# A change to a kernel

A Trainium2 kernel in raw Bass. Each change is traced through the code before it is run; then its result is given, and at the end why.

## The inputs

From the reference program:

~~~python
D_MODEL = 2048
BATCH = 1
SEQ = 256
DEPTH = 2
N_A_LAYERS = DEPTH // 2
N_B_LAYERS = DEPTH - N_A_LAYERS
S5_WIDTH = D_MODEL
S5_GROUP = 16
S5_GROUPS = S5_WIDTH // S5_GROUP
S5_STATE = 64
DT_MIN = 1e-3
DT_MAX = 1e-1
FOX_HEAD_DIM = 128
FOX_HEADS = D_MODEL // FOX_HEAD_DIM
FOX_WIDTH = FOX_HEADS * FOX_HEAD_DIM
Q_BLOCK = 128
RMS_EPS = 1e-6
NEG_INF = -1e30
F32 = jnp.float32
CHUNK = 64
EPS = 1e-6
NEG_INF_2 = -1e30
ROPE_BASE = 10000.0
RET_HEADS = 8
RET_DK = 128
RET_DV = 256
RET_QK_W = RET_HEADS * RET_DK
RET_V_W = RET_HEADS * RET_DV
MLA_HEADS = 16
MLA_Q_RANK = 512
MLA_KV_RANK = 512
MLA_NOPE = 128
MLA_ROPE = 64
MLA_DV = 128
MLA_V_W = MLA_HEADS * MLA_DV
N_BRANCH = 2
IN_SPLITS = (RET_QK_W, RET_QK_W, RET_V_W, RET_V_W, MLA_Q_RANK, MLA_KV_RANK, MLA_ROPE, MLA_V_W, N_BRANCH * D_MODEL)
D_IN = 2 * RET_QK_W + 2 * RET_V_W + MLA_Q_RANK + MLA_KV_RANK + MLA_ROPE + MLA_V_W + N_BRANCH * D_MODEL
_drawn_inputs = setup_inputs
def setup_inputs(seed=0):
    out = dict(first_inputs(seed))
    for name, value in second_inputs(seed + 1).items():
        if name != "x":
            out[name + "_2"] = value
    return out
def setup_inputs(seed=0):
    import zlib
    import numpy as np
    out = dict(_drawn_inputs(seed))
    spreads = {}
    factors = {'s5_a_re': 8.0,
     's5_b_glu': 8.0,
     'kv_norm': 3.648,
     'b_mod_2': 8.0,
     'g_norm_2': 8.0,
     'g_cq_2': 8.0,
     'g_ckv_2': 8.0,
     'w_uq_2': 5.787,
     'g_final_2': 2.82}
    for name, (base, spread) in spreads.items():
        noise = np.random.default_rng([zlib.crc32(name.encode()), seed]).standard_normal(out[name].shape)
        drawn = base * np.exp(spread * noise) if base else spread * noise
        out[name] = __import__('jax').numpy.asarray(drawn.astype(out[name].dtype))
    for name, factor in factors.items():
        out[name] = (out[name] * factor).astype(out[name].dtype)
    return out
~~~

## The kernel

This version passes the check below. Parts that the changes do not touch are left out, as marked.

~~~python
from contextlib import ExitStack
import math
import numpy as np
import concourse.bass as bass
from concourse import mybir
F32 = mybir.dt.float32
F32R = mybir.dt.float32r
I32 = mybir.dt.int32
ALU = mybir.AluOpType
ACT = mybir.ActivationFunctionType
AXX = mybir.AxisListType.X
P = 128
T = 256
D = 2048
KT = D // P
# ... lines 16 to 19 left out
TB = 64
NTB = T // TB
# ... lines 22 to 28 left out
MODW = 1024
MOD_STEPS = KT
# ... lines 31 to 49 left out
JOBS, NBLOCKS = plan()
MOD_JOBS = [(None, n) for n in ("glu", "s5out", "k", "v", "q", "foxz")] + \
# ... lines 52 to 54 left out
VEC_AT = {n: KT * i for i, n in enumerate(VECS)}
# ... lines 56 to 66 left out
GELU_IN, GELU_CUBE = math.sqrt(2 / math.pi), 0.044715
NORMS = [("pre0", 4, D), ("post0", KT, D), ("mid", 4, D), ("post1", KT, D), ("pre_l0", 4, D), ("cq0", 1, 512), ("ckv0", 1, 512),
         ("pre_l1", KT, D), ("cq1", 1, 512), ("ckv1", 1, 512), ("final", KT, D)]
SPLITS = [("pre0", 4), ("gelu", 4), ("s5gated", 4), ("kv", 4), ("pre1", 4), ("foxgated", 4)] + \
         [(f"{n}{l}", g) for l in range(2) for n, g in
          (("pre_l", 4), ("cq", 1), ("ckv", 1), ("mlagated", 4), ("retgated", 4), ("merged", 4))]
def running(pairs):
    out, n = {}, 0
    for name, k in pairs:
        out[name] = n
        n += k
    return out
# ... lines 79 to 85 stand in the diff
ROPE_L = 8 + 1 + 2 * MLA_G
def hybrid_program(nc, x_t, wstream, modstream, vecs, s5_adt, s5_b, s5_c, fox_bf, positions,
                   eye, rope_inv, rope_swap, masks, decay, out, stop=None):
    K = 1024
    BASE, TOP = 16512, 229344
    nblocks = NBLOCKS if stop is None else STOP_BLOCKS[stop]
    with ExitStack() as ctx:
        used = [BASE]
        def at(name, shape, dt, off):
            assert off + 4 * int(np.prod(shape[1:])) <= TOP, (name, off)
            return nc.alloc_sbuf_tensor_at(name, shape, dt, offset=off)
# ... lines 97 to 101 left out
        o_h, o_xs = take(16 * K), take(32 * K)
        o_raw, o_hi, o_lo = take(RAW * 8 * K), take(SPL * 8 * K), take(SPL * 8 * K)
        o_mod, o_macc = take(2 * 4 * K), take(4 * K)
        o_w = [take(16 * K) for _ in range(3)]
        o_cr, o_stg = take(16 * K), take(8 * K)
        h = at("h", [P, KT, T], F32, o_h)
        xs = at("xs", [P, KT, 2, T], F32R, o_xs)
        raw = [at(f"raw{i}", [P, BW], F32, o_raw + i * 8 * K) for i in range(RAW)]
        whi = [at(f"whi{i}", [P, BW], F32R, o_hi + i * 8 * K) for i in range(SPL)]
        wlo = [at(f"wlo{i}", [P, BW], F32R, o_lo + i * 8 * K) for i in range(SPL)]
        modw = [at(f"modw{i}", [P, MODW], F32, o_mod + i * 4 * K) for i in range(2)]
        modacc = at("modacc", [P, MODW], F32, o_macc)
        w1, w2, w3 = (at(f"w{i + 1}", [P, KT, T], F32, o_w[i]) for i in range(3))
# ... lines 115 to 119 left out
        trig = at("trig", [P, 2, 2, T], F32, take(4 * K))
        acctmp = at("acctmp", [P, 2, T], F32, take(2 * K))
        vec = at("vec", [P, NVEC], F32, take(4 * NVEC))
        modv = [at(f"modv{l}", [P, 48], F32, take(192)) for l in range(2)]
        cact = at("cact", [P, KT], F32, take(64))
        gsc = at("gsc", [P, KT], F32, take(64))
        rstd = at("rstd", [P, T], F32, take(K))
        krope = at("krope", [P, T], F32, take(K))
# ... lines 128 to 130 left out
        state = [at(f"state{i}", [P, 2, PAIRS, TB], F32, o) for i, o in enumerate((o_hi, o_xs))]
        s5bd = [at(f"s5bd{i}", [P, PAIRS, 2 * GC], F32, o_xs + i * 8 * K) for i in range(2)]
        s5tmp = [at(f"s5tmp{i}", [P, PAIRS, GC], F32, o_xs + 16 * K + i * 4 * K) for i in range(2)]
        s5braw = at("s5braw", [P, 2, PAIRS, GC], F32, o_w[0])
        s5craw = at("s5craw", [P, 2, PAIRS, GC], F32, o_w[0] + 8 * K)
        bt = [at(f"bt{i}", [P, KT, P], F32, o_w[2] + i * 8 * K) for i in range(2)]
        ct = [at(f"ct{i}", [P, PAIRS, 2 * GC], F32, o_cr + i * 8 * K) for i in range(2)]
        adt = at("adt", [P, 3, PAIRS], F32, o_xs + 24 * K)
        sm = [at(f"sm{i}", [P, PAIRS], F32, o_xs + 25 * K + i * 256) for i in range(12)]
        abar_same = at("abar_same", [P, 2, PAIRS], F32, o_mod)
        abar_cross = at("abar_cross", [P, 2, PAIRS], F32, o_mod + 512)
        hsame = at("hsame", [P, 2, PAIRS], F32, o_mod + K)
# ... lines 143 to 148 stand in the diff
        smx = at("smx", [P, 2, 384], F32, o_stg)
        ptx = at("ptx", [P, 2, 384], F32, o_stg + 3 * K)
        vtx = at("vtx", [P, 2, T], F32, o_stg + 6 * K)
        rvt = at("rvt", [P, 2, 2, T], F32, o_stg + 3 * K)
        cqr = at("cqr", [P, 4, T], F32, o_cr)
        ckr = at("ckr", [P, 4, T], F32, o_cr + 4 * K)
        cqs = at("cqs", [P, 4, 2, T], F32R, o_h)
        cks = at("cks", [P, 4, 2, T], F32R, o_h + 8 * K)
        qkv_b = at("qkv_b", [P, 12, T], F32, o_cr)
        stg_tiles = at("stg_tiles", [P, 8, T], F32, o_stg)
        zsig = at("zsig", [P, 4, T], F32, o_cr + 6 * K)
        angs = [at(f"angs{i}", [P, T], F32, o_stg + i * K) for i in range(4)]
        posi = at("posi", [P, T], I32, o_stg + 7 * K)
# ... lines 162 to 166 left out
        def sem(name):
            if name not in sems:
                sems[name] = ctx.enter_context(nc.semaphore(name))
            return sems[name]
        raw_loaded = [sem(f"raw_loaded{i}") for i in range(RAW)]
        mod_loaded = [sem(f"mod_loaded{i}") for i in range(2)]
        (w_hi_done, w_lo_done, acc_done, acc_low_copied, acc_summed, mod_acc, mod_reduced, mod_added,
         x_staged, x_hi_done, x_lo_done, sq_done, sq_used, ms_ready, ms_rooted, rstd_ready, params_loaded,
         s5_loaded, rope_swapped, rope_done) = map(sem, (
             "w_hi_done", "w_lo_done", "acc_done", "acc_low_copied", "acc_summed", "mod_acc", "mod_reduced",
             "mod_added", "x_staged", "x_hi_done", "x_lo_done", "sq_done", "sq_used", "ms_ready", "ms_rooted",
# ... lines 178 to 182 left out
        def tile(buf, i):
            if isinstance(i, int):
                return buf[:, i, :]
            return buf[:, bass.ds(i, 1), :].rearrange("p a t -> p (a t)")
        def group(buf):
            return lambda g: buf[:, 4 * g:4 * g + 4, :]
        def vcol(name):
            return lambda i: vec[:, VEC_AT[name] + i:VEC_AT[name] + i + 1]
        def stg_half(g):
            return stg[:, g % 2, :, :]
        def head_tile(g, t):
            if g % 2 == 0:
                return w1[:, t, :]
            return qkv_b[:, t, :] if t < 12 else w1[:, t + 2, :]
        def linked(eng, name):
            s, n = sem(name), [0]
            def link(ins):
                n[0] += 1
                ins.then_inc(s, 1)
                eng.wait_ge(s, n[0])
            return link
        def blocks_of(eng, key, block, side=None, fresh=False):
            b0, _, nb, _ = JOBS[key]
# ... lines 206 to 216 left out
            with eng.Fori(1 if first else 0, nb // 4 - final) as i:
# ... lines 218 to 222 left out
        def tiles_of(key, j, s):
            b0, t0, nb, per = JOBS[key]
            if per == 1:
                return [(j + t0, s + t0, j, 0)]
            before = sum(per[:s])
            return [(t0 + before + q, t0 + before + q, before + q, q) for q in range(per[s])]
        def split_ahead(key, j):
            b0, _, nb, _ = JOBS[key]
# ... lines 231 to 236 stand in the diff
        def _(sp):
            sp.dma_start(h[:, :, :], x_t).then_inc(sem("x_loaded"), 16)
            for dst, src in ((vec[:, :], vecs), (ident[:, :], eye), (swaps[:, :, :], rope_swap), (invf[:, :], rope_inv),
                             (bfv[:, :], fox_bf)):
                sp.dma_start(dst, src).then_inc(params_loaded, 16)
            for dst, src in ((adt[:, :, :], s5_adt), (s5braw[:, :, :, :], s5_b), (s5craw[:, :, :, :], s5_c)):
                sp.dma_start(dst, src).then_inc(s5_loaded, 16)
            for n in range(RAW):
                sp.dma_start(raw[n][:, :], wstream[n]).then_inc(raw_loaded[n], 16)
            whole = nblocks // RAW
            with sp.Fori(1, whole) as i:
                for s in range(RAW):
                    sp.wait_ge(w_lo_done, i * RAW + (s - RAW + 1))
                    sp.dma_start(raw[s][:, :], wstream[bass.ds(i * RAW + s, 1), :, :].rearrange("a p n -> (a p) n")
                                 ).then_inc(raw_loaded[s], 16)
            for n in range(whole * RAW, nblocks):
                sp.wait_ge(w_lo_done, n - RAW + 1)
                sp.dma_start(raw[n % RAW][:, :], wstream[n]).then_inc(raw_loaded[n % RAW], 16)
            if stop is None:
                sp.wait_ge(sem("result_ready"), 1)
                sp.dma_start(out, w1[:, :, :]).then_inc(sem("result_stored"), 16)
                sp.wait_ge(sem("result_stored"), 16)
        @block.gpsimd
        def _(pool):
            pool.memset(part[:, :], 1.0 / 256).then_inc(sem("ones_set"), 1)
            pool.memset(ones_1[:, :], 1.0).then_inc(sem("ones_set"), 1)
            if stop == "uz":
                return
            pool.wait_ge(acc_summed, JOBS[(None, "glu")][1])
# ... lines 266 to 272 stand in the diff
            def load(m, s):
                src = modstream[m] if isinstance(m, int) else modstream[bass.ds(m, 1), :, :].rearrange("a p n -> (a p) n")
                pool.dma_start(modw[s][:, :], src).then_inc(mod_loaded[s], 16)
            nchunks = len(MOD_JOBS) if stop is None else STOP_CHUNKS[stop]
            for c in range(nchunks):
                if c == 0:
                    load(0, 0)
                    load(1, 1)
                with pool.Fori(1 if c == 0 else 0, MOD_STEPS // 2) as i:
                    for s in range(2):
                        pool.wait_ge(mod_acc, i * 2 + (s + (MOD_STEPS + 1) * c))
                        load(i * 2 + (s + MOD_STEPS * c), s)
        @block.scalar
        def _(act):
# ... lines 287 to 291 left out
            def project(key, side=None):
                b0 = JOBS[key][0]
                def one(j, s):
                    for t, par, _, _ in tiles_of(key, j, s):
# ... lines 296 to 302 left out
            def square_tile(name, buf, ready, n0):
                def side(j):
# ... lines 305 to 307 left out
                    act.activation(stg_tiles[:, j % 8, :], buf[:, j, :], ACT.Square).then_inc(sq_done, 1)
                return side
            def squares(name, src, staging):
                for g in range(NSQUARES[name]):
                    if g >= 2:
                        act.wait_ge(sq_used, SQ_BEFORE[name] + g - 1)
                    act.activation(staging(g), src(g), ACT.Square).then_inc(sq_done, 1)
# ... lines 315 to 317 left out
            def split_x(name, src, dst, tiles):
                if tiles:
                    act.wait_ge(acc_done, tiles)
                for g in range(SPLIT_GROUPS[name]):
                    if name in STAGED_BEFORE:
                        act.wait_ge(x_staged, STAGED_BEFORE[name] + g + 1)
# ... lines 324 to 328 left out
            def attend_slot(a0, k, heads):
                if k + 1 < heads:
                    i, a = k + 1, a0 + k + 1
                    act.wait_ge(sem("att_max"), a + 1)
                    for n, (lo, hi) in enumerate(((0, 128), (128, 384))):
# ... lines 334 to 351 left out
            act.activation(cact[:, :], vec[:, VEC_AT["c"]:VEC_AT["c"] + KT], ACT.Sigmoid).then_inc(sem("c_sigmoid"), 1)
# ... lines 353 to 362 left out
            squares("pre0", group(h), stg_half)
            root("pre0")
            act.wait_ge(sem("b_turned"), 8)
            split_x("pre0", stg_half, xs, 0)
            if stop == "norm0":
                return
            project((None, "u"))
            project((None, "z"))
# ... lines 371 to 376 stand in the diff
                if b:
                    act.wait_ge(sem("s5_scanned"), 4 * TB * (b - 1) + 4)
                for c in range(16):
                    half, r, j = c // 8, c // 4 % 2, c % 4
# ... lines 381 to 386 stand in the diff
                split_hi(32, 32)
# ... lines 388 to 402 stand in the diff
            act.wait_ge(sem("y_done"), 4 * NTB)
            act.dma_start(mask[:, :, :], masks).then_inc(sem("masks_loaded"), 16)
            project((None, "glu"))
            act.wait_ge(acc_summed, JOBS[(None, "s5out")][1])
            for i in range(KT):
                last = act.activation(w3[:, i, :], w3[:, i, :], ACT.Sigmoid, bias=vcol("b_glu")(i))
                if i % 4 == 3:
                    last.then_inc(sem("glu_gate"), 1)
            for g in range(4):
                if g >= 2:
                    act.wait_ge(x_staged, STAGED_BEFORE["s5gated"] + g - 1)
                act.activation(stg_half(g), group(w2)(g), ACT.Sigmoid).then_inc(sem("z_gate"), 1)
            split_x("s5gated", group(w1), xs, JOBS[(None, "s5out")][1])
            project((None, "s5out"), side=square_tile("post0", w3, acc_summed, JOBS[(None, "s5out")][1]))
            root("post0")
            for g in range(4):
# ... lines 419 to 421 left out
                act.activation(stg_half(g), group(h)(g), ACT.Square).then_inc(sq_done, 1)
            root("mid")
            split_x("kv", stg_half, xs, JOBS[(None, "k")][1])
# ... lines 425 to 429 left out
            split_x("pre1", stg_half, xs, JOBS[(None, "q")][1])
            def forget(j):
                if j == 0:
                    act.wait_ge(sem("forget_in"), 1)
                    link(act.activation(fcum[0:FOX_H, 1, :], fcum[0:FOX_H, 0, :], ACT.Abs))
                    act.activation(fcum[0:FOX_H, 1, :], fcum[0:FOX_H, 1, :], ACT.Exp, scale=-1.0).then_inc(sem("forget_exp"), 1)
# ... lines 436 to 440 left out
            for g in range(4):
                act.activation(group(w3)(g), group(w3)(g), ACT.Copy, scale=FOX_SCALE).then_inc(sem("q_scaled"), 1)
            attend_slot(0, -1, FOX_H)
            def z_gate(g):
# ... lines 445 to 447 left out
                act.activation(zsig[:, :, :], group(w1)(g), ACT.Sigmoid).then_inc(sem("silu_gate"), 1)
# ... lines 449 to 456 left out
            for g in range(4):
                act.wait_ge(sem("silu_used"), g + 1)
                act.activation(xs[:, 4 * g:4 * g + 4, 0, :], group(w3)(g), ACT.Copy).then_inc(x_hi_done, 1)
            project((None, "foxout"), side=square_tile("post1", w1, acc_summed, JOBS[(None, "foxout")][1]))
# ... lines 461 to 463 left out
            for l in range(2):
                silu0, gates0 = 4 + 8 * l, 8 * l
                if l == 0:
# ... lines 467 to 473 left out
                    squares("pre_l0", group(h), stg_half)
# ... lines 475 to 477 left out
                split_x(f"pre_l{l}", stg_half, xs, JOBS[(l, "rq")][1])
# ... lines 479 to 490 left out
                def norm_side(j):
                    g = j // 4
                    if j % 4 == 0:
                        act.wait_ge(sem("gn_centred"), 4 * l + g + 1)
                        act.activation(stg_half(0), group(w2)(g), ACT.Square).then_inc(sem("gn_squared"), 1)
# ... lines 496 to 498 left out
                    if j % 4 == 2:
                        act.activation(group(w3)(g), group(w3)(g), ACT.Sigmoid).then_inc(sem("ga_gate"), 1)
                    if j == 15:
                        act.wait_ge(sem("ga_gate"), 4 * l + 4)
                        act.dma_start(away["ga_gate"], w3[:, :, :]).then_inc(sem("ga_away"), 16)
                act.wait_ge(acc_summed, JOBS[(l, "rg")][1])
                project((l, "rg"), side=norm_side)
                def silu_side(j):
# ... lines 507 to 511 left out
                    act.activation(stg_half(j), group(w1)(j), ACT.Sigmoid).then_inc(sem("silu_gate"), 1)
                project((l, "cq"), side=silu_side)
                def cq_side(j):
                    if j == 0:
                        act.wait_ge(sem("silu_used"), silu0 + 4)
                        act.dma_start(away["gated_retention"], w2[:, :, :]).then_inc(sem("gated_away"), 16)
                    if j == 1:
                        squares(f"cq{l}", lambda g: cqr[:, :, :], lambda g: stg_half(0))
# ... lines 520 to 525 left out
                def mg_side(j):
                    if j == 0:
                        squares(f"ckv{l}", lambda g: ckr[:, :, :], lambda g: stg_half(0))
# ... lines 529 to 531 left out
                    if j % 4 == 3:
# ... lines 533 to 536 left out
                        act.activation(stg_half(g), group(w2)(g), ACT.Sigmoid).then_inc(sem("silu_gate"), 1)
# ... lines 538 to 546 left out
                for g in range(4):
                    act.wait_ge(sem("att_stored"), a0 + 4 * g + 4)
                    act.activation(xs[:, 4 * g:4 * g + 4, 0, :], group(w2)(g), ACT.Copy).then_inc(x_hi_done, 1)
                def back_side(j):
                    if j < 4:
                        act.activation(group(w3)(j), group(w3)(j), ACT.Sigmoid).then_inc(sem("gb_gate"), 1)
                    if j == 0:
                        act.wait_ge(sem("gated_away"), 16 * (l + 1))
                        act.wait_ge(x_lo_done, SPLIT_BEFORE[f"mlagated{l}"] + 4)
                        act.dma_start(w2[:, :, :], away["gated_retention"]).then_inc(sem("gated_back"), 16)
# ... lines 557 to 560 left out
                split_x(f"retgated{l}", group(w2), xs, JOBS[(l, "retproj")][1])
                def ga_side(j):
                    if j == 4:
                        act.wait_ge(sem("mla_weighed"), 4 * (l + 1))
                        act.dma_start(w3[:, :, :], away["ga_gate"]).then_inc(sem("ga_back"), 16)
                project((l, "retproj"), side=ga_side)
                split_x(f"merged{l}", group(w1), xs, JOBS[(l, "out")][1])
# ... lines 568 to 574 left out
        def _(dve):
            link = linked(dve, "dve_step")
            def split_lo(n, s):
                dve.wait_ge(w_hi_done, n + 1)
                dve.tensor_tensor(out=wlo[s % SPL][:, :], in0=raw[s % RAW][:, :], in1=whi[s % SPL][:, :].bitcast(F32),
                                  op=ALU.subtract).then_inc(w_lo_done, 1)
            def project(key, dest, rows=P, side=None):
                b0 = JOBS[key][0]
                mod = MOD_JOBS.index(key) if key in MOD_JOBS else None
                if mod is not None:
                    if mod:
# ... lines 586 to 603 stand in the diff
                    l, c = divmod(mod, MOD_CHUNKS)
                    b = VEC_AT[f"b_mod{l}"] + 8 * c
                    dve.tensor_tensor(out=modv[l][:, 8 * c:8 * c + 8], in0=bank[5][:, 0:8], in1=vec[:, b:b + 8],
                                      op=ALU.add).then_inc(mod_added, 1)
                    dve.wait_ge(mod_added, mod + 1)
            def rms(name):
                dve.wait_ge(sq_used, SQ_BEFORE[name] + NSQUARES[name])
                dve.tensor_scalar(rstd[:, :], bank[0][:, 0:T], 256 / OVER[name], EPS, ALU.mult, ALU.add
# ... lines 612 to 620 left out
            def norm_split(name, src, scale, shift=None, staged=stg_half, dst=xs):
                n, g0 = SPLIT_GROUPS[name], SPLIT_BEFORE[name]
                for g in range(n + 1):
                    if g < n:
                        if g >= 2:
                            dve.wait_ge(x_lo_done, g0 + g - 1)
                        for k in range(4):
                            ins = dve.scalar_tensor_tensor(out=staged(g)[:, k, :], in0=src[:, 4 * g + k, :], scalar=scale(4 * g + k),
                                                           in1=rstd[:, :], op0=ALU.mult, op1=ALU.mult)
                            if shift is not None:
                                ins.then_inc(sem("norm_scaled"), 1)
                                normed[0] += 1
                        if shift is not None:
                            for k in range(4):
                                dve.wait_ge(sem("norm_scaled"), normed[0] - 3 + k)
                                ins = dve.tensor_scalar(staged(g)[:, k, :], staged(g)[:, k, :], shift(4 * g + k), None, ALU.add)
                        ins.then_inc(x_staged, 1)
                    if g >= 1:
                        split_x(name, staged, dst, g - 1)
            def add_normed(src, scale, total):
                for i in range(KT):
                    dve.scalar_tensor_tensor(out=src[:, i, :], in0=src[:, i, :], scalar=scale(i), in1=rstd[:, :],
                                             op0=ALU.mult, op1=ALU.mult).then_inc(sem("post_scaled"), 1)
                for g in range(4):
                    dve.wait_ge(sem("post_scaled"), KT * total + 4 * g + 4)
                    dve.tensor_tensor(out=group(h)(g), in0=group(h)(g), in1=group(src)(g), op=ALU.add
                                      ).then_inc(sem("residual"), 1)
                dve.wait_ge(sem("residual"), 4 * total + 4)
            def reduce_angle(dst, src, k, quarter):
                link(dve.tensor_scalar(k, src, 1 / (2 * math.pi), 0.25 if quarter else 0.0, ALU.mult, ALU.add))
                link(dve.tensor_scalar(k, k, MAGIC, None, ALU.add))
                link(dve.tensor_scalar(k, k, MAGIC, None, ALU.subtract))
                link(dve.scalar_tensor_tensor(out=dst, in0=k, scalar=-TWO_PI_1, in1=src, op0=ALU.mult, op1=ALU.add))
                link(dve.scalar_tensor_tensor(out=dst, in0=k, scalar=-TWO_PI_2, in1=dst, op0=ALU.mult, op1=ALU.add))
                link(dve.scalar_tensor_tensor(out=dst, in0=k, scalar=-TWO_PI_3, in1=dst, op0=ALU.mult, op1=ALU.add))
                if quarter:
                    link(dve.tensor_scalar(dst, dst, math.pi / 2, None, ALU.add))
                return dve.tensor_scalar(dst, dst, PI, -PI, ALU.min, ALU.max)
            def tt(out_, a, b, op):
                return dve.tensor_tensor(out=out_, in0=a, in1=b, op=op)
            def rope(u, swapped, x, tmp, kind, n):
# ... lines 662 to 665 left out
                tt(x, x, tmp, ALU.add).then_inc(rope_done, 1)
            def attend_slot(a0, k, heads, scale, kind, finish):
                if k + 1 < heads:
# ... lines 669 to 672 left out
                    link(dve.scalar_tensor_tensor(out=smx[:, i % 2, :], in0=bank[i % 2][:, 0:384], scalar=scale,
                                                  in1=mask[:, kind, :], op0=ALU.mult, op1=ALU.add))
# ... lines 675 to 709 left out
            link(tt(S[7], S[7], S[8], ALU.add))
# ... lines 711 to 713 left out
            link(tt(S[8], S[8], S[9], ALU.add))
# ... lines 715 to 721 left out
            for r, (x, y, op) in enumerate(((0, 1, ALU.subtract), (1, 0, ALU.add))):
# ... lines 723 to 733 left out
            tt(cact[:, :], cact[:, :], vec[:, VEC_AT["c"]:VEC_AT["c"] + KT], ALU.mult).then_inc(sem("cact_ready"), 1)
            if stop == "prep":
                return
            split_lo(0, 0)
            split_lo(1, 1)
            rms("pre0")
            norm_split("pre0", h, vcol("norm_pre0"))
            if stop == "norm0":
                return
            project((None, "u"), lambda j: tile(w1, j))
            project((None, "z"), lambda j: tile(w2, j))
# ... lines 745 to 754 stand in the diff
                    if n0:
                        dve.wait_ge(scanned, n0)
                    tt(hsame[:, :, :], abar_same[:, :, :], prev, ALU.mult).then_inc(scanned, 1)
                    tt(hcross[:, :, :], abar_cross[:, :, :], prev[:, ::-1, :], ALU.mult).then_inc(scanned, 1)
                    dve.wait_ge(scanned, n0 + 1)
                    tt(hsame[:, :, :], hsame[:, :, :], now, ALU.add).then_inc(scanned, 1)
                    dve.wait_ge(scanned, n0 + 3)
                    tt(now, hsame[:, :, :], hcross[:, :, :], ALU.add).then_inc(scanned, 1)
            def y_out(b):
                if b:
                    dve.wait_ge(sem("s5_out"), 2 * b)
                ub = w1[:, :, b * TB:(b + 1) * TB]
                tt(ytmp[:, :, :], ub, over(vec[:, VEC_AT["s5_d"]:VEC_AT["s5_d"] + KT], TB), ALU.mult).then_inc(sem("y_skip"), 1)
                dve.wait_ge(sem("y_skip"), b + 1)
                dve.wait_ge(sem("y_done"), 4 * (b + 1))
                for half in range(2):
                    ks = slice(8 * half, 8 * half + 8)
# ... lines 772 to 797 stand in the diff
            dve.wait_ge(sem("cact_ready"), 1)
            project((None, "glu"), lambda j: tile(w3, j))
            for g in range(4):
                dve.wait_ge(sem("glu_gate"), g + 1)
                link(tt(group(w1)(g), group(w1)(g), group(w3)(g), ALU.mult))
                link(tt(group(w1)(g), group(w1)(g), group(w2)(g), ALU.mult))
                dve.wait_ge(sem("z_gate"), g + 1)
                tt(group(w1)(g), group(w1)(g), stg_half(g), ALU.mult).then_inc(x_staged, 1)
            for g in range(4):
                dve.wait_ge(x_staged, STAGED_BEFORE["s5gated"] + g + 1)
                split_x("s5gated", group(w1), xs, g)
            project((None, "s5out"), lambda j: tile(w3, j))
            rms("post0")
            add_normed(w3, vcol("norm_post0"), 0)
# ... lines 812 to 817 left out
            project((None, "k"), lambda j: tile(w1, j))
            project((None, "v"), lambda j: tile(w2, j))
            project((None, "f"), lambda j: krope[0:FOX_H, :], rows=FOX_H)
            F = [fcum[0:FOX_H, i, :] for i in range(5)]
            def forget(j):
                if j == 0:
                    dve.tensor_scalar(F[0], krope[0:FOX_H, :], bfv[:, :], None, ALU.add).then_inc(sem("forget_in"), 1)
                    dve.wait_ge(sem("forget_exp"), 1)
                    dve.tensor_scalar(F[1], F[1], 1.0, None, ALU.add).then_inc(sem("forget_1p"), 1)
                if j == 1:
# ... lines 828 to 830 left out
                    link(dve.tensor_tensor_scan(out=F[2], data0=F[3], data1=F[0], initial=0.0, op0=ALU.mult, op1=ALU.add))
                    dve.tensor_scalar(F[4], F[2], -1.0, None, ALU.mult).then_inc(sem("cum_ready"), 1)
            norm_split("pre1", h, vcol("norm_pre1"))
            project((None, "q"), lambda j: tile(w3, j), side=forget)
# ... lines 835 to 839 left out
            def fox_slot(k):
                attend_slot(0, k, FOX_H, 1.0, 0, lambda i, o: dve.tensor_copy(w3[:, i, :], o))
            def z_mul(g):
                dve.wait_ge(sem("att_stored"), 4 * g + 4)
                silu_mul(0, g, group(w1)(g), zsig[:, :, :], group(w3)(g))
# ... lines 845 to 849 left out
            project((None, "foxz"), lambda j: tile(w1, j), side=fox_side)
# ... lines 851 to 853 left out
            for g in range(4):
                dve.wait_ge(sem("silu_used"), g + 1)
                split_x("foxgated", group(w3), xs, g)
            project((None, "foxout"), lambda j: tile(w1, j))
            rms("post1")
            add_normed(w1, vcol("norm_post1"), 1)
            if stop == "fox":
                return
            for l in range(2):
# ... lines 863 to 871 left out
                link(dve.tensor_scalar(gsc[:, :], mv[:, KT:2 * KT], 1.0, None, ALU.add))
# ... lines 873 to 875 left out
                project((l, "rq"), lambda j: tile(w1, j))
                project((l, "rk"), lambda j: tile(w1, j + RET_H))
                def rope_side(j):
                    if j == 1:
                        dve.wait_ge(sem("trig_ready"), 2)
                    if j % 2:
                        u = j // 2
                        rope(ROPE_L * l + u, bank[u % 4][:, :], w1[:, 2 * u:2 * u + 2, :], stg[:, u % 2, 0:2, :], 0, 2)
                project((l, "rv"), lambda j: tile(w2, j), side=rope_side)
                def ret_side(j):
# ... lines 886 to 898 left out
                    if i >= 0:
                        dve.wait_ge(sem("ret_out"), RET_H * l + i + 1)
                        dve.tensor_copy(w2[:, 2 * i:2 * i + 2, :], bank[4 + i % 2][:, :].rearrange("p (a t) -> p a t", a=2)
                                        ).then_inc(sem("ret_stored"), 1)
                project((l, "ga"), lambda j: tile(w3, j), side=ret_side)
                pair = lambda ap: ap.rearrange("p (a b) t -> p a b t", a=2)
                vst = stg[:, 1, 0:2, :]
                def norm_side(j):
                    g = j // 4
                    n = 4 * l + g + 1
                    if j % 4 == 0:
                        dve.wait_ge(sem("gn_mean"), n)
                        mean = bank[0][:, :].rearrange("p (a b t) -> p a b t", a=2, b=1).to_broadcast([P, 2, 2, T])
                        tt(pair(group(w2)(g)), pair(group(w2)(g)), mean, ALU.subtract).then_inc(sem("gn_centred"), 1)
                    if j % 4 == 1:
                        dve.wait_ge(sem("gn_var"), n)
                        dve.tensor_scalar(vst, bank[1][:, :].rearrange("p (a t) -> p a t", a=2), EPS, None, ALU.add
                                          ).then_inc(sem("gn_eps"), 1)
                    if j % 4 == 2:
# ... lines 918 to 920 left out
                        tt(pair(group(w2)(g)), pair(group(w2)(g)), vb, ALU.mult).then_inc(sem("gn_normed"), 1)
                project((l, "rg"), lambda j: tile(w1, j), side=norm_side)
                dve.wait_ge(sem("gn_normed"), 4 * l + 4)
                project((l, "cq"), lambda j: tile(cqr, j),
                        side=lambda j: silu_mul(silu0, j, group(w1)(j), stg_half(j), group(w2)(j)))
# ... lines 926 to 930 left out
                def mg_side(j):
# ... lines 932 to 936 left out
                    if j % 4 == 3:
                        g = j // 4
                        dve.wait_ge(sem("silu_gate"), silu0 + 4 + g + 1)
                        tt(group(w2)(g), group(w2)(g), stg_half(g), ALU.mult).then_inc(sem("silu_used"), 1)
                dve.wait_ge(sem("gated_away"), 16 * (l + 1))
                project((l, "mg"), lambda j: tile(w2, j), side=mg_side)
                dve.wait_ge(sem("silu_used"), silu0 + 8)
                a0 = FOX_H + MLA_H * l
                def mla_slot(k):
                    attend_slot(a0, k, MLA_H, MLA_SCALE, 1, lambda i, o: tt(w2[:, i, :], w2[:, i, :], o, ALU.mult))
                for g in range(MLA_G):
# ... lines 948 to 956 left out
                    project((l, f"gb{g}"), lambda j: w3[:, HG * g + j, :], side=lambda j: mla_slot(HG * g + j - 1))
# ... lines 958 to 960 left out
                for g in range(4):
                    split_x(f"mlagated{l}", group(w2), xs, g)
                project((l, "mlaproj"), lambda j: tile(w1, j))
                dve.wait_ge(sem("gated_back"), 16 * (l + 1))
                for g in range(4):
                    split_x(f"retgated{l}", group(w2), xs, g)
                dve.wait_ge(acc_summed, JOBS[(l, "retproj")][1])
                def merge_side(j):
                    if j < 4:
                        dve.wait_ge(sem("gb_gate"), 4 * l + j + 1)
                        tt(group(w1)(j), group(w1)(j), group(w3)(j), ALU.mult).then_inc(sem("mla_weighed"), 1)
# ... lines 972 to 974 left out
                    if j >= 8:
# ... lines 976 to 978 left out
                        link(tt(two(w3), two(w3), two(w2), ALU.mult))
                        ins = tt(two(w1), two(w1), two(w3), ALU.add)
                        if j % 2:
                            ins.then_inc(x_staged, 1)
                        else:
                            ins.then_inc(sem("merged_half"), 1)
                project((l, "retproj"), lambda j: tile(w2, j), side=merge_side)
                for g in range(4):
                    dve.wait_ge(sem("merged_half"), 4 * l + g + 1)
                    dve.wait_ge(x_staged, STAGED_BEFORE[f"merged{l}"] + g + 1)
                    split_x(f"merged{l}", group(w1), xs, g)
                dve.wait_ge(sem("residual_back"), 16 * (l + 1))
                def residual_side(j):
                    dve.wait_ge(acc_summed, JOBS[(l, "out")][1] + j + 1)
                    dve.scalar_tensor_tensor(out=h[:, j, :], in0=w2[:, j, :], scalar=mv[:, 2 * KT + j:2 * KT + j + 1],
                                             in1=h[:, j, :], op0=ALU.mult, op1=ALU.add).then_inc(sem("h_updated"), 1)
                project((l, "out"), lambda j: tile(w2, j), side=residual_side)
# ... lines 996 to 1000 left out
            for i in range(KT):
                last = dve.scalar_tensor_tensor(out=w1[:, i, :], in0=h[:, i, :], scalar=vcol("g_final")(i), in1=rstd[:, :],
# ... lines 1003 to 1005 left out
        def _(pe):
            def project(key, x_split, fresh=None, cols=P, kts=KT, side=None, before_mod=None):
                b0 = JOBS[key][0]
                def one(j, s):
                    pe.wait_ge(w_lo_done, j + (b0 + 1))
                    w = (b0 + s) % SPL
                    for t, par, _, q in tiles_of(key, j, s):
                        if positive(j, t - 1):
                            pe.wait_ge(acc_summed, t - 1)
                        for k in range(kts):
                            if fresh and isinstance(j, int) and j == 0 and q == 0 and k % 4 == 0:
# ... lines 1017 to 1024 left out
                if key in MOD_JOBS:
                    mod = MOD_JOBS.index(key)
                    pe.wait_ge(mod_acc, (MOD_STEPS + 1) * (mod + 1))
                    if before_mod:
                        pe.wait_ge(*before_mod)
                    for j in range(MODW // P):
                        mm = pe.matmul(bank[5][:, j:j + 1], modacc[:, j * P:(j + 1) * P], ones_1[:, :], start=True, stop=True)
# ... lines 1032 to 1087 left out
            rms("pre0", stg_half)
# ... lines 1089 to 1092 left out
            if stop == "uz":
                return
            def inputs(b):
                pe.wait_ge(sem("u_sliced"), b + 1)
                for c in range(16):
# ... lines 1098 to 1101 left out
                    for k in range(8):
                        for q in range(4):
                            mm = pe.matmul(bank[j][32 * q:32 * q + 32, k * TB:(k + 1) * TB], bt[r][rows, 8 * half + k, 32 * q:32 * q + 32],
                                           uslice[b % 2][rows, 8 * half + k, :], start=True, stop=True)
                            if k == 7:
                                mm.then_inc(sem("bu_done"), 1)
            def outputs(b):
                pe.wait_ge(sem("s5_scanned"), 4 * TB * (b + 1))
                if b >= 2:
                    pe.wait_ge(sem("s5_out"), 2 * (b - 1))
                for k in range(KT):
                    for r in range(2):
                        for j in range(4):
                            mm = pe.matmul(ybank[b % 2][k // 8][32 * j:32 * j + 32, k % 8 * TB:(k % 8 + 1) * TB],
# ... lines 1116 to 1120 left out
            for b in range(NTB + 1):
                if b < NTB:
# ... lines 1123 to 1125 left out
            if stop == "scan":
                return
            if stop == "gelu":
                return
            project((None, "glu"), xs, fresh="gelu")
# ... lines 1131 to 1133 left out
            rms("mid", stg_half)
# ... lines 1135 to 1142 left out
            def fox_scores(i, b):
                sel = ident[:, i:i + 1]
                for n, (lo, m) in enumerate(((0, P), (P, T))):
                    o = b[:, lo:lo + m]
                    pe.matmul(o, w3[:, i, n * P:(n + 1) * P], w1[:, i, 0:m], start=True, stop=False)
# ... lines 1148 to 1151 left out
            fox_slot = lambda k: attend_slot(0, k, FOX_H, fox_scores, lambda i: w2[:, i, :])
# ... lines 1153 to 1157 left out
            project((None, "foxout"), xs, fresh="foxgated", side=sum_side("post1"))
# ... lines 1159 to 1161 left out
            for l in range(2):
                if l == 0:
                    pe.wait_ge(ms_ready, NORM_NO["pre_l0"])
                    rms("pre_l0", stg_half)
                project((l, "rq"), xs, fresh=f"pre_l{l}")
                project((l, "rk"), xs)
                def rope_side(j):
                    if j % 2:
# ... lines 1170 to 1174 left out
                        rope(bank[u % 4][:, :], w1[:, 2 * u:2 * u + 2, :], 0)
                project((l, "rv"), xs, side=rope_side)
                def ret_score(i):
# ... lines 1178 to 1180 left out
                    q, k, b = w1[:, i, :], w1[:, RET_H + i, :], bank[i % 2]
# ... lines 1182 to 1185 left out
                    for m in range(2):
                        for e in range(2):
                            mm = pe.transpose(bank[2 + i % 2][:, m * T + e * P:m * T + (e + 1) * P],
                                              w2[:, 2 * i + e, m * P:(m + 1) * P], ident[:, :])
# ... lines 1190 to 1215 left out
                def norm_side(j):
                    g = j // 4
                    if j % 4 == 0:
                        pe.wait_ge(sem("ret_stored"), RET_H * (l + 1))
                        src, b, done = group(w2)(g), bank[0], sem("gn_mean")
                    elif j % 4 == 1:
                        pe.wait_ge(sem("gn_squared"), 4 * l + g + 1)
                        src, b, done = stg_half(0), bank[1], sem("gn_var")
# ... lines 1224 to 1232 left out
                project((l, "ckv"), xs, side=lambda j: rms(f"cq{l}", lambda g: stg_half(0)) if j == 2 else None)
                project((l, "kr"), xs)
                def mg_side(j):
                    if j == 1:
                        rms(f"ckv{l}", lambda g: stg_half(0))
# ... lines 1238 to 1242 left out
                def mla_scores(i, b):
# ... lines 1244 to 1248 left out
                    for n, (lo, w) in enumerate(((0, P), (P, T))):
# ... lines 1250 to 1265 left out
                    project((l, f"gb{g}"), xs, side=lambda j: mla_slot(HG * g + j - 1))
                for k in range(MLA_H - 1, MLA_H + 2):
                    mla_slot(k)
                project((l, "mlaproj"), xs, fresh=f"mlagated{l}", before_mod=(sem("att_stored"), a0 + MLA_H))
                project((l, "retproj"), xs, fresh=f"retgated{l}")
                nxt = "pre_l1" if l == 0 else "final"
                project((l, "out"), xs, fresh=f"merged{l}", side=sum_side(nxt))
                sum_tile(nxt, KT - 1)
# ... lines 1274 to 1279 stand in the diff
               "layer1": _end((1, "out"))}
STOP_CHUNKS = {"s5": 2, "fox": 6, "layer0": 12, "layer1": 12}
_INS = ["x_t", "wstream", "modstream", "vecs", "s5_adt", "s5_b", "s5_c", "fox_bf", "positions",
        "eye", "rope_inv", "rope_swap", "masks", "decay"]
def shape_constants():
    out = {"eye": np.eye(P, dtype=np.float32)}
    inv = np.zeros((P, 2), np.float32)
    p = np.arange(P)
    for j, dim in enumerate((128, 64)):
# ... lines 1289 to 1293 left out
    for j, dim in enumerate((128, 64)):
# ... lines 1295 to 1302 left out
    for j, seen in enumerate((k <= q, k // 64 <= q // 64)):
# ... lines 1304 to 1380 left out
~~~

## The check

Each version is built for the chip and then run in the instruction-level simulator with its race detector on. The run must end, and the outputs must be finite and agree with the reference within bounds. A version can fail by a data race, a semaphore race, a deadlock, NaN or inf, wrong values, a read of memory that it has not written, or a refusal by the build. The simulator fills memory that was never written with NaN and refuses most reads of bytes that still belong to an earlier tile.

## Change 1, to the kernel above

~~~diff
--- before.py
+++ after.py
@@ -79,7 +79,7 @@
 NORM_NO = {n: i for i, (n, _, _) in enumerate(NORMS)}
 SQ_BEFORE = running([(n, k) for n, k, _ in NORMS])
 SPLIT_BEFORE = running(SPLITS)
-STAGED_BEFORE = running([(n, g) for n, g in SPLITS if n[:-1] not in ("mlagated", "retgated") and n != "foxgated"])
+STAGED_BEFORE = running([(n, g) for n, g in SPLITS if n[:-1] not in ("mlagated", "retgated") and n not in ("gelu", "foxgated")])
 NSQUARES = {n: k for n, k, _ in NORMS}
 OVER = {n: f for n, _, f in NORMS}
 SPLIT_GROUPS = dict(SPLITS)
@@ -143,6 +143,7 @@
         hcross = at("hcross", [P, 2, PAIRS], F32, o_mod + K + 512)
         uslice = [at(f"uslice{i}", [P, KT, TB], F32, o_stg + i * 4 * K) for i in range(2)]
         ytmp = at("ytmp", [P, KT, TB], F32, o_mod + 2 * K)
+        gtmp = at("gtmp", [P, KT, TB], F32, o_mod + 6 * K)
         mask = at("mask", [P, 2, 384], F32, o_cr + 12 * K)
         dmat = at("dmat", [P, RET_H, 384], F32, o_cr)
         fcum = at("fcum", [P, 5, T], F32, o_cr)
@@ -231,6 +232,17 @@
             return not isinstance(j, int) or (b0 + j + SPL < nblocks and not (key == (None, "z") and j >= nb - SPL))
         def positive(j, n):
             return not isinstance(n, int) or n > 0
+        def y_of(b):
+            return w1[:, :, b * TB:(b + 1) * TB]
+        def gelu(eng, b):
+            eng.wait_ge(sem("gelu_squared"), b + 1)
+            eng.tensor_scalar(gtmp[:, :, :], gtmp[:, :, :], GELU_CUBE, 1.0, ALU.mult, ALU.add).then_inc(sem("gelu_cubic"), 1)
+            eng.wait_ge(sem("gelu_cubic"), b + 1)
+            eng.tensor_tensor(out=gtmp[:, :, :], in0=gtmp[:, :, :], in1=y_of(b), op=ALU.mult).then_inc(sem("gelu_arg"), 1)
+            eng.wait_ge(sem("gelu_tanh"), b + 1)
+            eng.tensor_scalar(gtmp[:, :, :], gtmp[:, :, :], 0.5, 0.5, ALU.mult, ALU.add).then_inc(sem("gelu_share"), 1)
+            eng.wait_ge(sem("gelu_share"), b + 1)
+            eng.tensor_tensor(out=y_of(b), in0=gtmp[:, :, :], in1=y_of(b), op=ALU.mult).then_inc(sem("gelu_done"), 1)
         engines = ctx.enter_context(ExitStack())
         block = engines.enter_context(nc.Block())
         @block.sync
@@ -266,7 +278,9 @@
             for b in range(NTB):
                 if b >= 2:
                     pool.wait_ge(sem("bu_done"), 64 * (b - 1))
-                pool.tensor_copy(uslice[b % 2][:, :, :], w1[:, :, b * TB:(b + 1) * TB]).then_inc(sem("u_sliced"), 1)
+                pool.tensor_copy(uslice[b % 2][:, :, :], y_of(b)).then_inc(sem("u_sliced"), 1)
+            for b in range(NTB - 1):
+                gelu(pool, b)
             if stop in ("scan", "gelu"):
                 return
             pool.wait_ge(sem("s5_out"), 2 * NTB)
@@ -371,6 +385,13 @@
             if stop == "uz":
                 return
             act.wait_ge(acc_done, 32)
+            def gelu_act(b):
+                act.wait_ge(sem("s5_out"), 2 * (b + 1))
+                if b:
+                    act.wait_ge(sem("gelu_done"), b)
+                act.activation(gtmp[:, :, :], y_of(b), ACT.Square).then_inc(sem("gelu_squared"), 1)
+                act.wait_ge(sem("gelu_arg"), b + 1)
+                act.activation(gtmp[:, :, :], gtmp[:, :, :], ACT.Tanh, scale=GELU_IN).then_inc(sem("gelu_tanh"), 1)
             for b in range(NTB):
                 if b >= 2:
                     act.wait_ge(sem("y_done"), 4 * (b - 1))
@@ -381,6 +402,9 @@
                     act.wait_ge(sem("bu_done"), 4 * (b * 16 + c + 1))
                     act.activation(state[b % 2][:, r, :, :].rearrange("q (k j) t -> q j k t", j=4)[:, j, 8 * half:8 * half + 8, :],
                                    bank[j][:, :].rearrange("q (k t) -> q k t", t=TB), ACT.Copy).then_inc(sem("bu_copied"), 1)
+                if b >= 2:
+                    gelu_act(b - 2)
+            gelu_act(NTB - 2)
             act.wait_ge(sem("y_done"), 4 * (NTB - 1))
             act.wait_ge(sem("s5_scanned"), 4 * TB * (NTB - 1) + 4)
             if nblocks > 32:
@@ -388,15 +412,8 @@
                 split_hi(33, 33)
             if stop == "scan":
                 return
-            act.wait_ge(sem("s5_out"), 2 * NTB)
-            for g in range(5):
-                if g < 4:
-                    if g >= 2:
-                        act.wait_ge(x_staged, STAGED_BEFORE["gelu"] + g - 1)
-                    act.activation(stg_half(g), group(w1)(g), ACT.Square).then_inc(sem("gelu_squared"), 1)
-                if g >= 1:
-                    act.wait_ge(sem("gelu_arg"), g)
-                    act.activation(stg_half(g - 1), stg_half(g - 1), ACT.Tanh, scale=GELU_IN).then_inc(sem("gelu_tanh"), 1)
+            gelu_act(NTB - 1)
+            act.wait_ge(sem("gelu_done"), NTB)
             split_x("gelu", group(w1), xs, 32)
             if stop == "gelu":
                 return
@@ -586,18 +603,18 @@
                         dve.wait_ge(mod_reduced, mod)
                     dve.memset(modacc[:, :], 0.0).then_inc(mod_acc, 1)
                 def one(j, s):
+                    if mod is not None:
+                        dve.wait_ge(mod_loaded[s % 2], j * 8 + (8 * (mod * MOD_STEPS - s % 2) + 16))
+                        dve.wait_ge(mod_acc, j + (1 + (MOD_STEPS + 1) * mod))
+                        dve.scalar_tensor_tensor(out=modacc[:, :], in0=modw[s % 2][:, :],
+                                                 scalar=cact[:, bass.ds(j, 1)] if not isinstance(j, int) else cact[:, j:j + 1],
+                                                 in1=modacc[:, :], op0=ALU.mult, op1=ALU.add).then_inc(mod_acc, 1)
                     for t, par, jt, _ in tiles_of(key, j, s):
                         dve.wait_ge(acc_low_copied, t + 1)
                         dve.tensor_tensor(out=dest(jt), in0=acc[par % 2][0:rows, 0:T], in1=acctmp[0:rows, par % 2, :],
                                           op=ALU.add).then_inc(acc_summed, 1)
                     if split_ahead(key, j):
                         split_lo(j + (b0 + SPL), b0 + s + SPL)
-                    if mod is not None:
-                        dve.wait_ge(mod_loaded[s % 2], j * 8 + (8 * (mod * MOD_STEPS - s % 2) + 16))
-                        dve.wait_ge(mod_acc, j + (1 + (MOD_STEPS + 1) * mod))
-                        dve.scalar_tensor_tensor(out=modacc[:, :], in0=modw[s % 2][:, :],
-                                                 scalar=cact[:, bass.ds(j, 1)] if not isinstance(j, int) else cact[:, j:j + 1],
-                                                 in1=modacc[:, :], op0=ALU.mult, op1=ALU.add).then_inc(mod_acc, 1)
                 blocks_of(dve, key, one, side)
                 if mod is not None:
                     dve.wait_ge(mod_reduced, mod + 1)
@@ -745,10 +762,10 @@
             if stop == "uz":
                 return
             link(dve.memset(state[1][:, :, :, TB - 1], 0.0))
-            def scan(b):
+            def scan(b, t0=0, t1=TB):
                 dve.wait_ge(sem("bu_copied"), 16 * (b + 1))
                 scanned = sem("s5_scanned")
-                for t in range(TB):
+                for t in range(t0, t1):
                     n0 = 4 * (b * TB + t)
                     now = state[b % 2][:, :, :, t]
                     prev = state[b % 2][:, :, :, t - 1] if t else state[1 - b % 2][:, :, :, TB - 1]
@@ -772,26 +789,19 @@
                     tt(ub[:, ks, :], ytmp[:, ks, :], ybank[b % 2][half][:, :].rearrange("q (k t) -> q k t", t=TB), ALU.add
                        ).then_inc(sem("s5_out"), 1)
             for b in range(NTB):
-                scan(b)
+                scan(b, 0, TB // 2)
                 if b:
                     y_out(b - 1)
+                scan(b, TB // 2)
             if nblocks > 32:
                 split_lo(32, 32)
                 split_lo(33, 33)
             y_out(NTB - 1)
             if stop == "scan":
                 return
-            dve.wait_ge(sem("s5_out"), 2 * NTB)
+            dve.wait_ge(sem("gelu_done"), NTB - 1)
+            gelu(dve, NTB - 1)
             for g in range(4):
-                dve.wait_ge(sem("gelu_squared"), g + 1)
-                link(dve.tensor_scalar(stg_half(g), stg_half(g), GELU_CUBE, 1.0, ALU.mult, ALU.add))
-                tt(stg_half(g), stg_half(g), group(w1)(g), ALU.mult).then_inc(sem("gelu_arg"), 1)
-                dve.wait_ge(sem("gelu_tanh"), g + 1)
-                link(dve.scalar_tensor_tensor(out=group(w1)(g), in0=stg_half(g), scalar=1.0, in1=group(w1)(g),
-                                              op0=ALU.add, op1=ALU.mult))
-                dve.tensor_scalar(group(w1)(g), group(w1)(g), 0.5, None, ALU.mult).then_inc(x_staged, 1)
-            for g in range(4):
-                dve.wait_ge(x_staged, STAGED_BEFORE["gelu"] + g + 1)
                 split_x("gelu", group(w1), xs, g)
             if stop == "gelu":
                 return
@@ -1274,6 +1284,13 @@
                 if stop == f"layer{l}":
                     break
         engines.close()
+        if stop is not None:
+            with nc.Block() as b2:
+                @b2.sync
+                def _(sp):
+                    for i, t in enumerate((h, w1, w2, h if stop in ("uz", "scan", "gelu") else w3)):
+                        sp.dma_start(out[i], t[:, :, :]).then_inc(sem("dbg"), 16)
+                    sp.wait_ge(sem("dbg"), 64)
 def _end(key):
     return JOBS[key][0] + JOBS[key][2]
 STOP_BLOCKS = {"prep": 4, "norm0": 4, "uz": 32, "scan": 32, "gelu": 32, "s5": 64, "fox": 145, "layer0": _end((0, "out")),
~~~

### Trace

1. Hunks in order.
- `STAGED_BEFORE` drops "gelu"; this concerns `x_staged` thresholds.
- `gtmp` is a new SBUF tensor at `o_mod + 6 * K`.
- `y_of` and `gelu(eng, b)` are new, with semaphores gelu_squared, gelu_cubic, gelu_arg, gelu_tanh, gelu_share, gelu_done, and buffers `gtmp` and `w1`.
- Pool runs `gelu(pool, b)` for b = 0..2 after its uslice copies.
- ACT gains `gelu_act(b)`; the old staged GELU loop goes.
- In DVE `project`, the modulation step moves ahead of the `acc_summed` work.
- `scan` is cut in two halves, with `y_out(b - 1)` between them.
- DVE's GELU loop becomes `gelu(dve, 3)`, and its split no longer waits on `x_staged`.
- A debug block is added for `stop is not None`.

2. Where does `gtmp` lie? KT * TB * 4 = 16 * 64 * 4 = 4096 bytes, so it covers o_mod+6K to o_mod+10K. `ytmp` covers +2K to +6K, and `hcross` begins at +1.5K; these touch no byte of `gtmp`. `modw[i]` sits at `o_mod + i * 4 * K` with 1024 fp32, so `modw[1]` covers +4K to +8K. The top 2K of `modw[1]` is the bottom 2K of `gtmp`. If `take` is contiguous, `modacc` at `o_macc` is +8K to +12K and shares the other half; the `modw[1]` overlap does not depend on `take`. Users of those tensors must therefore be ordered against every GELU block. No space grows.

3. Handshake for blocks 0 to 2. b=0: ACT waits `s5_out` ≥ 2, squares `y_of(0)` into `gtmp`, gelu_squared = 1. Pool waits 1, forms the cubic factor, gelu_cubic = 1, waits, multiplies by y, gelu_arg = 1. ACT waits 1, tanh, gelu_tanh = 1. Pool waits, scales, gelu_share = 1, waits, writes `y_of(0)`, gelu_done = 1. Block 1's Square waits `gelu_done` ≥ 1, so `gtmp` is free. Block 2 repeats with 2 and 3. Each Pool step waits for its predecessor's semaphore, which also satisfies the Trainium skill's GPSIMD warning that consecutive Pool instructions are no barrier. All operands are SBUF, so Pool never touches PSUM. The formula y * (0.5 * tanh(GELU_IN * (y + 0.044715 y³)) + 0.5) matches the removed one.

4. Does Pool's write of `w1` meet a reader or writer of the same block? DVE's `y_out(b)` finishes block b with `s5_out` = 2(b+1), which ACT's Square waited for. The uslice copies of block b fed the matmuls behind `y_done`, hence precede `y_out(b)`. The blocks are disjoint column ranges, so `y_out(b+1)` touches other bytes. Closed by `act.wait_ge(sem("s5_out"), 2 * (b + 1))`.

5. Can the new order deadlock? ACT at b=2 copies block 2 and then runs `gelu_act(0)`, needing `s5_out` ≥ 2. DVE raises that midway through `scan(1)`, whose bu_copied ≥ 32 is already met. `y_out(0)` needs y_done ≥ 4, and PE's `outputs(0)` needs s5_scanned 256, complete after `scan(0)`. Pool must have reached its GELU: its b=3 copy waits bu_done ≥ 128, given by inputs 0 and 1. At the tail, `gelu_act(2)` needs s5_out ≥ 6 from mid `scan(3)`, whose bu_copied ≥ 64 ACT has already sent. The PE loop body at 1123-1125 is left out, but nothing printed closes a cycle.

6. Split scan: at t=32, n0 = 4(b*64+32), and `prev` is column 31 of the same state buffer; the recurrence waits are kept. `y_out` uses `ytmp`, w1 and ybank, which are not scan scratch. Counts of s5_scanned still rise by 256 per block.

7. Last block. DVE waits `gelu_done` ≥ 3 and enters `gelu(dve, 3)`. ACT in `gelu_act(3)` waits `s5_out` ≥ 8 and gelu_done ≥ 3, then writes `gtmp` with Square, and later Tanh; DVE writes it between and after. What does Pool do meanwhile? After `gelu(pool, 2)` its next lines are `if stop in ("scan", "gelu"): return` (skipped with stop None), then `pool.wait_ge(sem("s5_out"), 2 * NTB)`, i.e. 8. The hunk ends there and line 273 is `def load(m, s)`; nothing stands between. At c == 0 Pool issues `load(0, 0)` and `load(1, 1)` with no further wait.

8. `load(1, 1)` is `pool.dma_start(modw[s][:, :], src)`, a write of o_mod+4K to +8K. It becomes legal at s5_out = 8 and gelu block 2 being issued by Pool. ACT's Square of block 3 becomes legal at s5_out = 8 and gelu_done = 3. From there the two chains share no semaphore: nothing in Pool waits gelu_done ≥ 4, and nothing in `gelu_act(3)` or `gelu(dve, 3)` waits on `mod_loaded`. `s5_out` used to suffice because it covered the last use of `ytmp`, the only modw scratch live that late; the old GELU worked in stg. Now `gtmp` is live beyond it. Bytes o_mod+6K to +8K are written by the DMA and read and written by ACT and DVE, unordered.

9. Could a later wait in the chain order it indirectly? `mod_loaded` is waited on only in DVE `project((None, "glu"))`, after `gelu(dve, 3)`; that orders the consumer after the load, not the load after GELU. Issue order on Pool says nothing about ACT or DVE. The finding stands: a data race on `modw[1]` against `gtmp`. If the load lands during block 3, either y or the modulation weights would be corrupted as well.

10. Remaining places. `modacc` is memset by DVE in the glu project, behind DVE's own `gelu` and its splits; ACT's `split_x("gelu")` follows `act.wait_ge(sem("gelu_done"), NTB)`, so the hi parts read finished data. DVE's `split_x` body is left out. `x_staged` loses four increments and `STAGED_BEFORE` loses the same four, so s5gated thresholds agree.

11. Modulation moved earlier in `one`: it waits `mod_loaded` and mod_acc j+1+17·mod; Pool's reload waits mod_acc alone, never `acc_summed`, so no cycle arises. The debug block is unreachable with stop None.

12. Weighing: the arithmetic, handshake and liveness hold up, but Pool's `load(1, 1)` is released by `s5_out` = 8 while block 3 still uses `gtmp` in the same bytes. The missing order is present on every schedule, so the race detector should report it before any comparison of values. The forecast is a data race.

Verdict before the run: it fails with a data race (chance of passing: 4 in 100).

### Result

The version failed with a data race.

~~~text
RaceCondition: Single-core race (core 0)
WRITE(modw1_60) without proper synchronization with prior op WRITE(gtmp_114) which is Activation instruction #159, but this WRITE is only synchronized with Activation instructions through #158. The current op is SDMA packets on SWDGE queue 0 (qPoolDynamic) engines 0,1,2,3,4,5,6,7,8,9,10,11,12,13,14,15 (#1 on engine 0).
Prior Instruction I-937 : ACT Activation wait:S[gelu_done]>=3 out=[dt.float32@gtmp_114_set:[[1024, 128], [1, 1024]]] in=[dt.float32@w1_62_set+192:[[4096, 128], [256, 16], [1, 64]], 0, 1, 0] func=ActivationFunctionType.Square  update:S[gelu_squared]++1
Current Instruction I-241 :  PL DMACopy out=[dt.float32@modw1_60_set:[[1024, 128], [1, 1024]]] in=[dt.float32@in_modstream_set+131072:[[1024, 128], [1, 1024]]] queue=qPoolDynamic mode=Copy oob_is_err=True cce_op=AluOpType.bypass single_packet=False ant_dge_precooked=False  update:S[mod_loaded1]+=16
~~~

## Trying a fix

Step 8 found it: the message pairs Activation #159, the block 3 Square into `gtmp` behind `gelu_done` ≥ 3, with Pool's `load(1, 1)` into `modw1`. Pool knows Activation only through #158. Waiting on Pool for `gelu_done` ≥ `NTB` covers all four blocks.

~~~diff
--- before.py
+++ after.py
@@ -285,4 +285,5 @@
                 return
             pool.wait_ge(sem("s5_out"), 2 * NTB)
+            pool.wait_ge(sem("gelu_done"), NTB)
             def load(m, s):
                 src = modstream[m] if isinstance(m, int) else modstream[bass.ds(m, 1), :, :].rearrange("a p n -> (a p) n")
~~~

`gelu_done` reaches 4 only after DVE's last use of `gtmp`, itself behind ACT's Square and Tanh, so both first loads follow every access. Block 3 needs no Pool work and DVE first waits for `mod_loaded` afterwards, so no cycle closes. No bytes or counts move. The remaining risk is a second fault around the left-out splits or the moved modulation step, which the early race hid; it weighs less than the closed order. Chance of passing: 85 in 100.

The patched version passed the check.

The run confirms that the added order removes the reported race and that no second fault hid behind it; the patched version was not run on a chip. The patch cures the fault and keeps the whole change. It gives up the overlap of `load(0, 0)` with block 3, although `modw[0]` ends at +4K and shares no byte with `gtmp`. "Block 3 needs no Pool work" holds for its own steps; its start needs Pool's `gelu_done` = 3, posted before the new wait.

## Why change 1 failed

The deciding rule comes from the code and the Trainium skill's overview: engines run in parallel and are ordered only by semaphores. Before the change, the wait for `s5_out` sufficed because the GELU worked in `stg` and `ytmp` was finished by then. A chip would be exposed too: the load could overwrite GELU data, or GELU could overwrite the weights (not run).

The trace in hindsight. Steps 2, 7 and 8 decided it: the byte overlap, Pool's unchanged wait, and the load released beside block 3.

Step 9 is false in "waited on only in DVE `project((None, "glu"))`": the wait stands in `project` for every key in `MOD_JOBS`, and glu is merely the first. Its conclusion holds, since all of those follow `gelu(dve, 3)`.

Step 5 left the PE loop body open and step 10 DVE's `split_x` body. The patched version shares those lines and passes, which settles both for the check.

To carry over. When scratch is added over a buffer that a DMA or another engine later writes, recompute the byte overlap and check that the waits ahead of that write cover the last use of the new scratch, not only that of the old scratch.
